# A change to a kernel

A Trainium2 kernel in raw Bass. Each change is traced through the code before it is run; then its result is given, and at the end why.

## The inputs

From the reference program:

~~~python
D_MODEL = 1024
BATCH = 1
SEQ = 512
DEPTH = 2
DEC_BATCH = 8
DEC_SEQ = 8
PAST_LEN = 4096
PAGE_SIZE = 128
N_EVEN = (DEPTH + 1) // 2
N_ODD = DEPTH // 2
CONV_A_DIM = D_MODEL // 2
CONV_A_W = 3
DN_HEADS = 4
DN_HEAD_DIM = (D_MODEL // 2) // DN_HEADS
DN_DIM = DN_HEADS * DN_HEAD_DIM
DN_CONV_W = 4
DN_CHUNK = 64
EVEN_IN = 3 * CONV_A_DIM + 4 * DN_DIM + 2 * DN_HEADS
RET_HEADS = 8
RET_QK_DIM = D_MODEL // RET_HEADS
RET_V_DIM = 2 * D_MODEL // RET_HEADS
RET_CHUNK = 64
ODD_IN = 2 * D_MODEL + 4 * D_MODEL
ROPE_BASE = 10000.0
D_FF = ((-(-8 * D_MODEL // 3) + 255) // 256) * 256
EPS = 1e-6
GN_EPS = 1e-5
kernel_name = "hybrid_conv_deltanet_retention_step"
F32 = jnp.float32
_drawn_inputs = setup_inputs
def setup_inputs(seed: int = 0) -> dict:
    key = jax.random.key(seed)
    ks = jax.random.split(key, 32)
    nrm = lambda k, shape, s: jax.random.normal(k, shape, F32) * s
    dt = jnp.exp(jax.random.uniform(ks[10], (N_EVEN, DN_HEADS), F32, np.log(1e-3), np.log(1e-1)))
    return {
        "x_prompt": nrm(ks[0], (BATCH, SEQ, D_MODEL), 1.0),
        "x_sample": nrm(ks[1], (DEC_BATCH, DEC_SEQ, D_MODEL), 1.0),
        "state_conv_a": nrm(ks[2], (N_EVEN, DEC_BATCH, CONV_A_W - 1, CONV_A_DIM), 1.0),
        "state_conv_qkv": nrm(ks[3], (N_EVEN, DEC_BATCH, DN_CONV_W - 1, 3 * DN_DIM), 1.0),
        "state_delta": nrm(ks[4], (N_EVEN, DEC_BATCH, DN_HEADS, DN_HEAD_DIM, DN_HEAD_DIM), 0.1),
        "state_ret": nrm(ks[5], (N_ODD, DEC_BATCH, RET_HEADS, RET_QK_DIM, RET_V_DIM), 1.0),
        "norm_mix": 1.0 + nrm(ks[6], (DEPTH, D_MODEL), 0.02),
        "norm_ffn": 1.0 + nrm(ks[7], (DEPTH, D_MODEL), 0.02),
        "final_norm": 1.0 + nrm(ks[8], (D_MODEL,), 0.02),
        "even_w_in": nrm(ks[9], (N_EVEN, D_MODEL, EVEN_IN), D_MODEL ** -0.5),
        "even_conv_a": nrm(ks[11], (N_EVEN, CONV_A_W, CONV_A_DIM), CONV_A_W ** -0.5),
        "even_conv_qkv": nrm(ks[12], (N_EVEN, DN_CONV_W, 3 * DN_DIM), DN_CONV_W ** -0.5),
        "even_a_log": jnp.log(jax.random.uniform(ks[13], (N_EVEN, DN_HEADS), F32, 1.0, 16.0)),
        "even_dt_bias": dt + jnp.log(-jnp.expm1(-dt)),
        "even_dn_norm": 1.0 + nrm(ks[14], (N_EVEN, DN_HEAD_DIM), 0.02),
        "even_w_out": nrm(ks[15], (N_EVEN, D_MODEL, D_MODEL), D_MODEL ** -0.5),
        "odd_w_in": nrm(ks[16], (N_ODD, D_MODEL, ODD_IN), D_MODEL ** -0.5),
        "odd_gn_g": 1.0 + nrm(ks[17], (N_ODD, 2 * D_MODEL), 0.02),
        "odd_gn_b": nrm(ks[18], (N_ODD, 2 * D_MODEL), 0.02),
        "odd_w_out": nrm(ks[19], (N_ODD, 2 * D_MODEL, D_MODEL), (2 * D_MODEL) ** -0.5),
        "ffn_w_gate": nrm(ks[20], (DEPTH, D_MODEL, D_FF), D_MODEL ** -0.5),
        "ffn_w_up": nrm(ks[21], (DEPTH, D_MODEL, D_FF), D_MODEL ** -0.5),
        "ffn_w_down": nrm(ks[22], (DEPTH, D_FF, D_MODEL), D_FF ** -0.5),
    }
def setup_inputs(seed=0):
    import zlib
    import numpy as np
    out = dict(_drawn_inputs(seed))
    spreads = {}
    factors = {'norm_ffn': 3.006,
     'final_norm': 2.991,
     'even_dn_norm': 6.645,
     'odd_gn_g': 6.752,
     'odd_gn_b': 6.799}
    for name, (base, spread) in spreads.items():
        noise = np.random.default_rng([zlib.crc32(name.encode()), seed]).standard_normal(out[name].shape)
        drawn = base * np.exp(spread * noise) if base else spread * noise
        out[name] = __import__('jax').numpy.asarray(drawn.astype(out[name].dtype))
    for name, factor in factors.items():
        out[name] = (out[name] * factor).astype(out[name].dtype)
    return out
~~~

## The kernel

This version passes the check below. Parts that the changes do not touch are left out, as marked.

~~~python
from contextlib import ExitStack
import numpy as np
import concourse.bass as bass
from concourse import mybir
F32 = mybir.dt.float32
F32R = mybir.dt.float32r
ALU = mybir.AluOpType
ACT = mybir.ActivationFunctionType
ds = bass.ds
P = 128
D = 1024
KT = D // P
TP = 512
NB, LS = 8, 8
TS = NB * LS
T = TP + TS
HALF = T // 2
FIRST_TOKENS = HALF
NC = TP // P
CA = D // 2
DN_H, DN_D = 4, 128
RET_H, RET_V = 8, 256
# ... lines 23 to 27 left out
WA, WQ = 3, 4
# ... lines 29 to 163 left out
class Steps:
    def __init__(self, sem, names):
        self.sem, self.names, self.at = sem, names, 0
    def done(self, ins, name):
        assert self.names[self.at % len(self.names)] == name, (name, self.names[self.at % len(self.names)])
        self.at += 1
        ins.then_inc(self.sem, 1)
    def wait(self, eng, i, name):
        eng.wait_ge(self.sem, i * len(self.names) + self.names.index(name) + 1)
MASKS = (1, 2, 4, 8, 16, 32, 64)
SQUARE = 32
SPREAD = P // 4
def constants():
    j, i = np.arange(P)[:, None], np.arange(P)[None, :]
    same = (j // LS == i // LS)[:TS, :TS]
    def spread_rows(a):
        rows = np.zeros((P, a.shape[1]))
# ... lines 181 to 184 left out
    ident, ones = (i == j), np.ones((P, P))
# ... lines 186 to 213 left out
ROWS_1 = 72
COL_CONV_A, COL_CONV_Q, COL_DN = ROWS_1, ROWS_1 + WA * 4, ROWS_1 + WA * 4 + WQ * 12
ROWS_2 = WA * 4 + WQ * 12 + 1
# ... lines 217 to 238 left out
def build(nc, x_prompt, x_sample, state_conv_a, state_conv_qkv, state_delta, state_ret, norm_mix, norm_ffn,
# ... lines 240 to 245 left out
    with ctx:
        def sb(stack, name, shape, dt=F32):
            return stack.enter_context(nc.sbuf_tensor(name, [P] + shape, dt))
        def sem(name):
            return ctx.enter_context(nc.semaphore(name))
        x = sb(ctx, "x", [KT, T])
        xn_hi = sb(ctx, "xn_hi", [KT, T], F32R)
# ... lines 253 to 258 left out
        cols = sb(ctx, "cols", [ROWS_1 + ROWS_2])
        eps = sb(ctx, "eps", [2])
        dtb, nega = sb(ctx, "dtb", [DN_H]), sb(ctx, "nega", [DN_H])
        spare = sb(ctx, "spare", [RAW_LAG + 2])
        n_sq, n_ss, n_rs = sb(ctx, "n_sq", [2, T]), sb(ctx, "n_ss", [T]), sb(ctx, "n_rs", [T])
        ident, ones, block = every[:, 0:P], every[:, P:2 * P], every[:, 2 * P:2 * P + NB]
        gather, pair = every[:, 2 * P + NB:2 * P + NB + TS], every[:, 2 * P + NB + TS:]
        y_rs = sb(ctx, "y_rs", [NC + 1])
        out_a, out_q = sb(ctx, "out_a", [4, 2 + 2 * NB]), sb(ctx, "out_q", [3, 4, 3 + 3 * NB])
        acc = ctx.enter_context(nc.psum_tensor("acc", [P, 2, 2, 512], F32))
        mx = ctx.enter_context(nc.psum_tensor("mx", [P, 4, 512], F32))
        with ExitStack() as m:
            n_xf = sb(m, "n_xf", [4, T])
            x_in = sb(m, "x_in", [NC + 1, D])
            rows_1 = sb(m, "rows_1", [P])
            rows_2 = sb(m, "rows_2", [P])
            rows_a = sb(m, "rows_a", [CA])
            rows_q = sb(m, "rows_q", [3 * CA])
        with ExitStack() as m:
# ... lines 278 to 303 left out
            ce = sb(m, "ce", [2 * P + 2 * TS + len(MASKS) * P])
# ... lines 305 to 349 left out
            oyh = sb(m, "oyh", [2, T], F32R)
            oyl = sb(m, "oyl", [2, T], F32R)
# ... lines 352 to 359 stand in the diff
        w_ready = sem("w_ready")
        multiplied = sem("multiplied")
# ... lines 362 to 367 stand in the diff
        q_lo = [sem("norm_lo_even"), sem("norm_lo_odd")]
        q_low = sem("norm_lo_late")
        f_raw = [sem(f"ffn_raw_in_{s}") for s in range(4)]
        f_hi, f_mul, f_x = sem("ffn_w_hi"), sem("ffn_multiplied"), sem("ffn_x_added")
        f_low = [sem("ffn_w_lo_gpsimd"), sem("ffn_w_lo_vector")]
        f_part = sem("ffn_x_part")
        s_sum, r_dve, r_act, r_h, p_dve, p_act, t_dve, t_act, t_pool = (Steps(sem("ffn_" + n), N) for n, N in (
            ("sums", SUMS), ("round_vector", ROUND_DVE), ("round_scalar", ROUND_ACT), ("round_hidden", ROUND_H), ("plain_vector", PLAIN_DVE),
            ("plain_scalar", PLAIN_ACT), ("t_vector", T_DVE), ("t_scalar", T_ACT), ("t_gpsimd", T_POOL)))
        state_in, state_free = sem("state_in"), sem("state_sent")
        ret_in, ret_free = sem("ret_in"), sem("ret_sent")
        rows_turned, rows_copied, rows_sent = sem("rows_turned"), sem("rows_copied"), sem("rows_sent")
        y_norm, y_turned, y_sent = sem("y_scaled"), sem("y_turned"), [sem("y_sent_0"), sem("y_sent_1")]
        y_row_v, y_row_s = sem("y_rows_by_vector"), sem("y_rows_by_scalar")
        e_pe, e_act, e_dve, e_pool = (Steps(sem("even_" + n), N) for n, N in (
            ("tensor", E_PE), ("scalar", E_ACT), ("vector", E_DVE), ("gpsimd", E_POOL)))
        a_pe, a_act, a_dve = (Steps(sem("gates_" + n), N) for n, N in (
            ("tensor", A_PE), ("scalar", A_ACT), ("vector", A_DVE)))
        o_pe, o_act, o_dve, o_pool = (Steps(sem("odd_" + n), N) for n, N in (
            ("tensor", O_PE), ("scalar", O_ACT), ("vector", O_DVE), ("gpsimd", O_POOL)))
        rotary = Steps(sem("odd_rotary"), ROTARY)
# ... lines 389 to 394 stand in the diff
            return ((acc[:, p, 0, 512 - FIRST_TOKENS:512], slice(0, FIRST_TOKENS)),
# ... lines 396 to 404 left out
        def emptied(eng, phase, i, n):
            eng.wait_ge(drained[plan.pair(phase, n)], plan.drained(phase, i, n) + 1)
# ... lines 407 to 410 left out
        def each_chunk(a):
            return a.unsqueeze(1).to_broadcast([P, NC, P])
# ... lines 413 to 418 left out
        O_K, O_Q, O_UNITS = D, 0, (2 * D, 2 * D + P, 4 * D, 4 * D + P)
        def load(sp, phase, i, j, dst, src, slots=1):
# ... lines 421 to 423 left out
            sp.dma_start(dst(raw[:, s, :]), src).then_inc(raw_in[s], 16)
# ... lines 425 to 428 left out
        def split_hi(act, phase, i, j, n=KT, again=False, first=False):
# ... lines 430 to 433 left out
            nc.scalar.activation(w_hi[:, d, 0:n * P], raw[:, s, 0:n * P], ACT.Copy).then_inc(hi_ready, 1)
# ... lines 435 to 447 left out
        def unit(pe, phase, i, j, a=0, b=KT, wait_norm=None, wait_late=None):
# ... lines 449 to 452 left out
            for k in range(a, b):
                hi, lo = w_hi[:, d, k * P:(k + 1) * P], w_lo[:, d, k * P:(k + 1) * P]
                if wait_late is not None:
                    pe.wait_ge(q_hi, wait_late * KT + k + 1)
# ... lines 457 to 460 left out
                pe.wait_ge(q_hi, wait_norm * KT + k + 1)
                for n, (w, mv) in enumerate(((hi, xn_hi), (lo, xn_hi), (hi, xn_lo))):
                    if mv is xn_lo:
                        pe.wait_ge(q_lo[k % 2], (wait_norm * KT + k) // 2 + 1)
# ... lines 465 to 473 left out
        def late_units(pe, norm, one, other):
            unit(pe, one[0], 0, one[1], 0, KT - 2, wait_late=norm)
            norm_sum(pe, norm)
# ... lines 477 to 492 left out
                    ins.then_inc(multiplied, 1)
# ... lines 494 to 500 stand in the diff
                pe.wait_ge(q_ss, ADDED[k] + first)
                for h in range(2):
                    ins = nc.tensor.matmul(mx[:, h, 0:HALF], ones, n_ss[:, h * HALF:(h + 1) * HALF], start=True,
                                           stop=first == KT)
# ... lines 505 to 511 stand in the diff
                ins.then_inc(q_sum if t == KT - 1 else q_ss, 1)
        LN_EXP, SILU = "natural_log_exp_and_others", "silu_and_others"
        def load_table(name):
            nc.scalar.preload_act_table_set(name)
        def square(act, k, t):
            if k in NORM_AFTER:
                emptied(act, *NORM_AFTER[k](t))
            else:
                act.wait_ge(f_x, feed.added(k // 2 - 1, len(WIDTHS) - 1, t))
            if t >= 2:
                act.wait_ge(q_ss, ADDED[k] + t - 1)
            nc.scalar.activation(n_sq[:, t % 2, :], x[:, t, :], ACT.Square).then_inc(q_sq, 1)
        def gain(k, t):
            return cols[:, COL_NORM[k] + t:COL_NORM[k] + t + 1]
        def square_and_scale(act, k, t):
            square(act, k, t)
            nc.scalar.activation(xn_hi[:, t, :], x[:, t, :], ACT.Copy, scale=gain(k, t)).then_inc(q_hi, 1)
        def square_and_weigh(act, k, t):
            square(act, k, t)
            nc.scalar.activation(x[:, t, :], x[:, t, :], ACT.Copy, scale=gain(k, t)).then_inc(y_norm, 1)
        def y_bank(c):
            return acc[:, c - 2, :, :] if c in (2, 3) else mx[:, 2:4, :] if c == 1 else mx[:, 0:2, :]
        def late_low(dve, k, t):
            dve.wait_ge(q_hi, k * KT + t + 1)
# ... lines 536 to 555 stand in the diff
                pool.wait_ge(q_ss, ADDED[k] + t)
                nc.gpsimd.tensor_tensor(n_ss[:, :], n_ss[:, :], n_sq[:, t % 2, :], ALU.add).then_inc(q_ss, 1)
        def low_part(eng, k, t):
            eng.wait_ge(q_hi, k * KT + t + 1)
# ... lines 560 to 582 stand in the diff
            dst = x[:, m, :] if isinstance(m, int) else x[:, m, :].rearrange("p a n -> p (a n)")
            nc.vector.tensor_tensor(dst, pair_view(p), dst, ALU.add).then_inc(drained[p], 1)
# ... lines 585 to 619 left out
        def operand_hi(act, layer, op):
# ... lines 621 to 626 left out
            nc.scalar.activation(ring_hi[:, feed.slot(layer, op), 0:src.shape[1]], src, ACT.Copy).then_inc(f_hi, 1)
# ... lines 628 to 647 left out
        def raw_given_back(sp, layer, m, c=len(WIDTHS) - 1):
# ... lines 649 to 688 left out
        def ffn_tensor(pe, layer):
# ... lines 690 to 694 left out
            def plain(op, unit_, half, low=None):
                r = take(op)
                for j in range(KT // 2):
                    t = half * KT // 2 + j
                    if low is not None:
                        if t == KT - 2:
                            norm_sum(pe, k)
                        pe.wait_ge(q_hi, k * KT + t + 1)
# ... lines 703 to 814 left out
        def ffn_scalar(act, layer, finish):
# ... lines 816 to 819 left out
            def gain_all(t):
                ins = nc.scalar.activation((xg_a, xg_b)[t // 4][:, t % 4, :], x[:, t, :], ACT.Copy, scale=gain(k, t))
                if t % 4 == 3:
                    t_act.done(ins, ("xa", "xb")[t // 4])
            for t in range(KT):
# ... lines 825 to 828 left out
                if t == 3:
                    if layer == 0:
                        act.wait_ge(state_free, 32 * DN_H + 1)
                    else:
                        act.wait_ge(ret_free, 32 * RET_H + 1)
# ... lines 834 to 840 stand in the diff
                waits.wait(act, now, before)
                steps.done(nc.scalar.activation(f_g[:, n, :], f_g[:, n, :], ACT.Silu), name)
            def h_high(steps, waits, now, t, name, before):
                waits.wait(act, now, before)
                steps.done(nc.scalar.activation(h_hi[:, t, :], h_raw[:, t, :], ACT.Copy), name)
            def t_high(which):
                t_dve.wait(act, layer, "T2" if which == 1 else f"T{which}")
                t_act.done(nc.scalar.activation(t_hi[:, which - 1], t_raw[:, which - 1], ACT.Copy),
# ... lines 849 to 865 left out
            def in_round(key):
# ... lines 867 to 870 left out
                if name[:2] == "P1":
                    r_act.done(nc.scalar.activation(acc[:, b, 1, 0:HALF], acc[:, b, 0, 512 - HALF:512], ACT.Copy),
# ... lines 873 to 941 left out
        def ffn_vector(dve, layer):
# ... lines 943 to 977 left out
            t_act.wait(dve, layer, "xb")
# ... lines 979 to 985 stand in the diff
            t_low(2)
# ... lines 987 to 993 left out
            plain(nc.vector.tensor_tensor(f_g[:, 1, :], pair_view(0), n_rs[:, :], ALU.mult), "fg1")
# ... lines 995 to 1038 left out
            def add_to_x(c, m):
                n = (layer * len(WIDTHS) + c) * KT + m + 1
                multiplied_by(dve, layer, feed.down(c, m, 1))
                nc.vector.tensor_tensor(f_g[:, m % 2, :], pair_view(m % 2), n_rs[:, :], ALU.mult).then_inc(f_part, 1)
# ... lines 1043 to 1104 left out
        def odd_scalar(act, phase, i, h, last=False):
# ... lines 1106 to 1141 left out
            o_act.done(nc.scalar.activation(halves(orv[:, :]), mx[:, 2:4, 0:HALF], ACT.Ln, bias=eps[:, 1:2],
                                            scale=1.0 / RET_V), "oln")
# ... lines 1144 to 1152 left out
            for d in range(2):
                o_dve.wait(act, h, f"y{d}")
                o_act.done(nc.scalar.activation(oyh[:, d, :], of[:, d, :], ACT.Copy), f"yh{d}")
            if last:
                for op in range(2):
                    operand_hi(act, 1, op)
                load_table(LN_EXP)
# ... lines 1160 to 1183 left out
        def first_rotary(dve):
            nc.vector.memset(rk[:, TP:], 0.0).then_inc(ret_free, 1)
# ... lines 1186 to 1192 stand in the diff
            dve.wait_ge(s_co, 17)
            dve.wait_ge(s_rqs, 1)
            for n in range(6):
                if n % 3 == 0:
                    emptied(dve, "odd_kq", 0, n // 3)
                turn_step(dve, 0, n)
        def odd_vector(dve, phase, i, h, last=False):
# ... lines 1200 to 1202 left out
            def values(j):
                p = plan.pair(phase, j)
                dve.wait_ge(multiplied, plan.summed(phase, i, j))
                nc.vector.tensor_tensor(va[:, j, 0:TP], pair_view(p)[:, 0:TP], n_rs[:, 0:TP], ALU.mult)
                nc.vector.tensor_tensor(spread(va[:, j, TP:]), pairs(pair_view(p)[:, TP:T]), pairs(n_rs[:, TP:T]),
                                        ALU.mult).then_inc(drained[p], 1)
            def gate_in(d):
                p = plan.pair(phase, 2 + d)
                dve.wait_ge(multiplied, plan.summed(phase, i, 2 + d))
                nc.vector.tensor_tensor(gs[:, d, :], pair_view(p), n_rs[:, :], ALU.mult).then_inc(drained[p], 1)
            nc.vector.tensor_copy(gnw[:, 0, :], cols[:, COL_GN_G:COL_GN_G + 16].rearrange("p (h g) -> p h g", g=2)
                                  [:, ds(h, 1), :].rearrange("p a g -> p (a g)"))
            nc.vector.tensor_copy(gnw[:, 1, :], cols[:, COL_GN_B:COL_GN_B + 16].rearrange("p (h g) -> p h g", g=2)
# ... lines 1216 to 1298 left out
        def copy_conv_rows(p):
            for n in (2 * p, 2 * p + 1):
                nc.scalar.wait_ge(rows_turned, n + 1)
                r = 2 + 2 * NB if n == 0 else 3 + 3 * NB
                nc.scalar.activation(out_rows[0:r, n, :], acc[0:r, p, n % 2, :], ACT.Copy).then_inc(rows_copied, 1)
        def odd_tensor(pe, phase, i, h, last=False):
# ... lines 1305 to 1384 left out
            for r in range(2):
                for j in range(4):
                    rows = slice(j * SPREAD, (j + 1) * SPREAD)
# ... lines 1388 to 1399 left out
        def odd_gpsimd(pool, phase, i, h, last=False):
# ... lines 1401 to 1403 left out
            o_pool.done(nc.gpsimd.tensor_tensor(kdm[:, :, :], kdt[:, NC, :].unsqueeze(1).to_broadcast([P, 2, P]),
                                                pair.unsqueeze(2).to_broadcast([P, 2, P]), ALU.mult), "kdm")
# ... lines 1406 to 1421 left out
                    operand_lo(pool, 1, op)
# ... lines 1423 to 1430 stand in the diff
                     else src.rearrange("(k p) -> k p", p=P))
                sp.dma_start(rows_1[at:at + a.shape[0], :], a).then_inc(s_par, 16)
                at += a.shape[0]
            at = 0
            for src in (even_conv_a, even_conv_qkv, even_dn_norm):
                a = (src[0].rearrange("w (k p) -> (w k) p", p=P) if len(src.shape) == 3 else src)
                sp.dma_start(rows_2[at:at + a.shape[0], :], a).then_inc(s_par, 16)
                at += a.shape[0]
# ... lines 1439 to 1447 stand in the diff
            def even_head(phase, i, h, last=False):
                for j, col in enumerate(E_UNITS):
# ... lines 1450 to 1469 left out
            def odd_head(phase, i, h, last=False):
                for j, col in enumerate(O_UNITS):
# ... lines 1472 to 1480 left out
                for j in range(2):
                    load(sp, phase, i, PLAIN[phase] + j, two_rows, w_oo.rearrange("(r g p) n -> r p g n", g=2, p=P)
# ... lines 1483 to 1488 stand in the diff
            for layer in range(2):
# ... lines 1490 to 1500 left out
            for c in range(NC + 1):
# ... lines 1502 to 1505 left out
                dst = y_prompt[0, c * P:(c + 1) * P, :] if c < NC else y_sample.rearrange("b t d -> (b t) d")
                n = P if c < NC else TS
                sp.dma_start(dst, y_out[0:n, c, :]).then_inc(y_sent[c % 2], 16)
# ... lines 1509 to 1513 left out
        def evacuate_conv(act, phase, i, n, buf):
            p = plan.pair(phase, n)
            act.wait_ge(multiplied, plan.summed(phase, i, n))
            nc.scalar.activation(buf[:, WQ - 1:SQ], pair_view(p)[:, 0:TP], ACT.Copy)
            nc.scalar.activation(sample_pad(buf, WQ - 1, PADQ)[:, :, WQ - 1:], seqs(pair_view(p)[:, TP:T]),
                                 ACT.Copy).then_inc(drained[p], 1)
        def even_scalar(act, phase, i, h, last=False):
            def inverse_root(name, bank, scale):
                e_act.done(nc.scalar.activation(halves(std[:, :]), mx[:, bank:bank + 2, 0:HALF], ACT.Ln,
                                                bias=eps[:, 0:1], scale=scale), name + "_ln")
# ... lines 1524 to 1532 left out
            e_pe.wait(act, h, "rows")
# ... lines 1534 to 1583 left out
            load_table(LN_EXP)
            emptied(act, phase, i, 4)
            e_act.done(nc.scalar.activation(yh[:, 0, :], ca1[:, 0:T], ACT.Copy), "yah")
            for c in range(NC):
                e_pe.wait(act, h, f"u{c}")
                e_act.done(nc.scalar.activation(uu[:, :], mx[:, 1, 256:384], ACT.Copy), f"uu{c}")
                if c == 2:
                    e_pe.wait(act, h, "us")
                    e_act.done(nc.scalar.activation(us_[0:TS, :], mx[0:TS, 2, P:2 * P], ACT.Copy), "us_")
# ... lines 1593 to 1600 left out
            e_act.done(nc.scalar.activation(sq[:, :], oT[:, :], ACT.Square), "o_sq")
# ... lines 1602 to 1604 left out
            e_act.done(nc.scalar.activation(yh[:, 1, :], yf[:, :], ACT.Copy), "ybh")
# ... lines 1606 to 1611 left out
            act.dma_start(delta_p[0, 0][ds(h, 1)].rearrange("a k v -> k (a v)"), s_p[:, :]).then_inc(state_free, 16)
            if not last:
# ... lines 1614 to 1630 stand in the diff
            evacuate_conv(act, "even_kq", 0, 0, cbuf)
            a_dve.wait(act, 0, "ad")
            a_act.done(nc.scalar.activation(g_ab[:, :, :], g_ab[:, :, :], ACT.Abs), "abs")
            a_act.wait(act, 0, "abs")
            a_act.done(nc.scalar.activation(g_ab[:, :, :], g_ab[:, :, :], ACT.Exp, scale=-1.0), "exp")
            act.wait_ge(s_gp, 32)
            a_act.done(nc.scalar.activation(nega[:, :], nega[:, :], ACT.Exp), "nega")
            a_act.wait(act, 0, "exp")
            a_act.done(nc.scalar.activation(g_ab[:, :, :], g_ab[:, :, :], ACT.Ln, bias=1.0), "ln")
            a_act.done(nc.scalar.activation(g_beta[:, :, :], gate[:, :, DN_H:2 * DN_H], ACT.Sigmoid), "beta")
            a_pe.wait(act, 0, "gcum")
            nc.scalar.activation(kdec[:, 0:NC, :], mx[:, 3, 0:NC * DN_H].rearrange("p (c h) -> p c h", h=DN_H),
                                 ACT.Exp)
            a_act.done(nc.scalar.activation(kdec[0:TS, NC, :], mx[0:TS, 3, 16:16 + DN_H], ACT.Exp), "kdec")
            evacuate_conv(act, "even_kq", 0, 1, cbq)
            with act.Fori(0, DN_H - 1) as i:
                even_scalar(act, "even", i, i)
# ... lines 1648 to 1668 stand in the diff
                nc.scalar.activation(y_out[0:n, c, :].rearrange("p (a n) -> p a n", a=2), y_bank(c)[0:n], ACT.Copy,
                                     scale=y_rs[0:n, c:c + 1]).then_inc(y_row_s, 1)
        def even_vector(dve, phase, i, h, last=False):
# ... lines 1672 to 1695 left out
            def beta_of(a, b, n):
                return bh[:, a:b].unsqueeze(2).to_broadcast([P, b - a, n])
            def beta_of_sample(n):
                return bh[0:TS, NC:NC + 1].to_broadcast([TS, n])
# ... lines 1700 to 1817 left out
            step(nc.vector.tensor_tensor(s_s[:, :, :], s_s[:, :, :],
                                         seqs(eg[:, TP:T])[:, :, LS - 1:LS].to_broadcast([P, NB, P]), ALU.mult), "s_dec")
            e_act.wait(dve, h, "o_inv")
            step(nc.vector.scalar_tensor_tensor(out=yf[:, :], in0=oT[:, :], scalar=cols[:, COL_DN:COL_DN + 1],
                                                in1=std[:, :], op0=ALU.mult, op1=ALU.mult), "on")
            emptied(dve, phase, i, 1)
# ... lines 1824 to 1836 left out
                    late_low(dve, 1, t)
        @block_.vector
# ... lines 1839 to 1857 stand in the diff
            step(nc.vector.memset(gate[:, :, :], 0.0), "zero")
            a_pe.wait(dve, 0, "ab_t")
            nc.vector.tensor_copy(gate[:, 0:NC, :], chunks(mx[:, 0, :])[:, :, P - 8:P])
            step(nc.vector.tensor_copy(gate[0:TS, NC, :], mx[0:TS, 1, P - 8:P]), "gate")
            dve.wait_ge(s_gp, 32)
            step(nc.vector.tensor_tensor(g_sp[:, :, :], gate[:, :, 0:DN_H],
                                         dtb[:, :].unsqueeze(1).to_broadcast([P, NC + 1, DN_H]), ALU.add), "sum")
# ... lines 1865 to 1868 left out
            step(nc.vector.tensor_scalar(nega[:, :], nega[:, :], -1.0, None, ALU.mult), "neg")
            step(nc.vector.tensor_tensor(g_g[:, :, :], g_rl[:, :, :],
                                         nega[:, :].unsqueeze(1).to_broadcast([P, NC + 1, DN_H]), ALU.mult), "g")
# ... lines 1872 to 1890 left out
            odd_vector(dve, "odd_end", 0, RET_H - 1, last=True)
# ... lines 1892 to 1898 stand in the diff
                                        y_rs[:, c:c + 1], None, ALU.mult).then_inc(y_row_v, 1)
        def even_tensor(pe, phase, i, h, last=False):
# ... lines 1901 to 1966 left out
            e_act.wait(pe, h, "q_sq")
# ... lines 1968 to 2025 left out
            if last:
                emptied(pe, phase, i, 3)
# ... lines 2028 to 2032 left out
            for half in range(2):
                rows = slice(half * TS // 2, (half + 1) * TS // 2)
                ins = mm(mx[:, 2 + half, :], kd[rows, NC, :], um[rows, 4 * half:4 * half + 4, :])
# ... lines 2036 to 2044 left out
        def _(pe):
            pe.wait_ge(s_zero, 1)
# ... lines 2047 to 2064 stand in the diff
                n = 2 * NB
                nc.tensor.transpose(mx[:, 1, t * n:(t + 1) * n], rows_a[0:n, t * P:(t + 1) * P], ident[0:n, 0:n])
            for t in range(12):
# ... lines 2068 to 2078 stand in the diff
            unit(pe, "even_kq", 0, 1, 1, 6)
            a_dve.wait(pe, 0, "g")
            pe.wait_ge(s_ce, 16)
# ... lines 2082 to 2097 left out
            def turn(c, first, last):
                n = P if c < NC else TS
                for t in range(first, last):
                    pe.wait_ge(y_norm, t + 1)
                    ins = nc.tensor.transpose(y_bank(c)[0:n, t // 4, (t % 4) * P:(t % 4 + 1) * P],
                                              x[:, t, c * P:c * P + n], ident)
                return ins
            for c in range(3):
                if c == 2:
# ... lines 2107 to 2113 stand in the diff
                ins = nc.tensor.matmul(acc[0:n, 1, 0, c:c + 1], n_sq[:, (KT - 1) % 2, c * P:c * P + n], ones[:, 0:1],
                                       start=False, stop=True)
# ... lines 2116 to 2122 stand in the diff
        def even_gpsimd(pool, phase, i, h, last=False):
# ... lines 2124 to 2139 left out
            nc.gpsimd.tensor_tensor(chunks(dm[:, 0:TP]), chunks(gr[:, 0:TP]),
                                    gcum[:, 0:NC, ds(h, 1)].to_broadcast([P, NC, P]), ALU.subtract)
            step(nc.gpsimd.tensor_tensor(dm[:, TP:T], gr[:, TP:T],
                                         gcum[:, NC, ds(h, 1)].to_broadcast([P, TS]), ALU.subtract), "df")
# ... lines 2144 to 2164 left out
            e_pool.done(nc.gpsimd.tensor_tensor(um[0:TS, :, :], us_[0:TS, :].unsqueeze(1).to_broadcast([TS, NB, P]),
                                                block[0:TS, :].unsqueeze(2).to_broadcast([TS, NB, P]), ALU.mult), "um")
# ... lines 2167 to 2173 left out
        def _(pool):
            for n, free in enumerate((w_ready,) * RAW_LAG + (state_free,)):
# ... lines 2176 to 2183 stand in the diff
                even_gpsimd(pool, "even", i, i)
            even_gpsimd(pool, "even_end", 0, DN_H - 1, last=True)
# ... lines 2186 to 2190 left out
_INS = ["x_prompt", "x_sample", "state_conv_a", "state_conv_qkv", "state_delta", "state_ret", "norm_mix", "norm_ffn",
        "final_norm", "even_w_in", "even_conv_a", "even_conv_qkv", "even_a_log", "even_dt_bias", "even_dn_norm",
        "even_w_out", "odd_w_in", "odd_gn_g", "odd_gn_b", "odd_w_out", "ffn_w_gate", "ffn_w_up", "ffn_w_down"]
_OUTS = [(1, TP, D), (NB, LS, D), (1, 1, WA - 1, CA), (1, 1, WQ - 1, 3 * CA), (1, 1, DN_H, DN_D, DN_D),
         (1, 1, RET_H, P, RET_V), (1, NB, WA - 1, CA), (1, NB, WQ - 1, 3 * CA), (1, NB, DN_H, DN_D, DN_D),
         (1, NB, RET_H, P, RET_V)]
def kernel(**inputs):
# ... lines 2198 to 2207 left out
    for n, shape in enumerate(_OUTS):
# ... lines 2209 to 2211 left out
    return tuple(r.results[0][f"out_{n}"] for n in range(len(_OUTS)))
~~~

## The check

Each version is built for the chip and then run in the instruction-level simulator with its race detector on. The run must end, and the outputs must be finite and agree with the reference within bounds. A version can fail by a data race, a semaphore race, a deadlock, NaN or inf, wrong values, a read of memory that it has not written, or a refusal by the build. The simulator fills memory that was never written with NaN and refuses most reads of bytes that still belong to an earlier tile. The race detector takes semaphore waits and drains, with what follows from them, as order. Queue order serves between TensorE's matmuls and transposes, except in the row-tile case below; on another engine it does not order a compute instruction's write after an earlier compute instruction's read, whatever the distance. It also counts as data races, when nothing orders them, two engines on one PSUM bank and 32-partition quadrant, reads included; two matmuls from different row tiles of one tiling mode into one bank and quadrant; and two Pool instructions in which different Q7 cores both read or both write the same 16 partitions, the cores being counted from each operand's start partition. A wait on an engine's compute instruction covers its earlier compute instructions. Most reads of SBUF or PSUM bytes last written under another tensor's name are refused, padding included.

## Change 1, to the kernel above

~~~diff
--- before.py
+++ after.py
@@ -352,8 +352,8 @@
         with ExitStack() as m:
             y_pad = sb(m, "y_pad", [5 * T])
             y_out = sb(m, "y_out", [NC + 1, D])
-        s_every, s_in, s_par, s_a, s_q, s_gp, s_ce = (sem(n) for n in (
-            "every_in", "x_in_landed", "rows_in", "rows_a_in", "rows_q_in", "gate_params_in", "even_consts_in"))
+        s_every, s_par, s_a, s_q, s_gp, s_ce = (sem(n) for n in (
+            "every_in", "rows_in", "rows_a_in", "rows_q_in", "gate_params_in", "even_consts_in"))
         s_co, s_ch = sem("odd_consts_in"), sem("head_decays_in")
         raw_in = [sem(f"raw_in_{s}") for s in range(4)]
         hi_ready = sem("w_hi_ready")
@@ -362,6 +362,9 @@
         drained = [sem("drained_0"), sem("drained_1")]
         s_setup_t, s_setup_c = sem("setup_transposed"), sem("setup_copied")
         s_eps = sem("constants_set")
+        s_x = [sem(f"x_chunk_{c}_landed") for c in range(NC + 1)]
+        s_rows_t, s_cols = sem("norm_rows_transposed"), sem("gains_set")
+        x_sq, x_ln, x_rs, x_wide = sem("x_squares"), sem("x_logs"), sem("x_roots"), sem("x_roots_by_token")
         s_zero = sem("zeros_set")
         q_sq, q_ss, q_sum, q_std, q_rs, q_xf, q_hi = (sem("norm_" + n) for n in (
             "squared", "added", "summed", "log", "inverse", "scaled", "hi"))
@@ -389,6 +392,7 @@
         s_rqs, s_gate = sem("rqs_zero"), sem("odd_gate_1")
         block_ = ctx.enter_context(nc.Block())
         zeros = xn_hi[:, :, :].rearrange("p k n -> p (k n)")[:, 0:512]
+        x_junk = n_xf[:, :, :].rearrange("p k n -> p (k n)")[:, 0:2 * D].rearrange("p (k n) -> p k n", k=2)
         def pair_view(p):
             return acc[:, p, :, :].rearrange("p a n -> p (a n)")[:, 512 - FIRST_TOKENS:512 - FIRST_TOKENS + T]
         def parts(p):
@@ -494,7 +498,7 @@
         NORM_AFTER = {0: lambda m: ("x", 0, m), 1: lambda m: ("even_end", 0, PLAIN["even_end"] + m),
                       3: lambda m: ("odd_end", 0, PLAIN["odd_end"] + m)}
         POOLED = (0, KT, KT, KT, KT - 1)
-        ADDED = (0, KT - 1, 2 * KT - 1, 3 * KT - 1, 4 * KT - 1)
+        ADDED = (0, 0, KT, 2 * KT, 3 * KT)
         def norm_sum(pe, k):
             first = POOLED[k]
             if first:
@@ -505,7 +509,7 @@
                 if first == KT:
                     ins.then_inc(q_sum, 1)
             for t in range(first, KT):
-                pe.wait_ge(q_sq, k * KT + t + 1)
+                pe.wait_ge(q_sq, (k - 1) * KT + t + 1)
                 for h in range(2):
                     ins = nc.tensor.matmul(mx[:, h, 0:HALF], ones, n_sq[:, t % 2, h * HALF:(h + 1) * HALF],
                                            start=t == 0, stop=t == KT - 1)
@@ -536,20 +540,14 @@
             nc.vector.scalar_tensor_tensor(out=xn_lo[:, t, :], in0=x[:, t, :], scalar=gain(k, t),
                                            in1=xn_hi[:, t, :].bitcast(F32), op0=ALU.mult,
                                            op1=ALU.subtract).then_inc(q_low, 1)
-        def norm_scalar(act, k, late=False):
-            if not late:
-                load_table(LN_EXP)
-            act.wait_ge(q_sum, k + 1)
+        def norm_scalar(act, k):
+            act.wait_ge(q_sum, k)
             nc.scalar.activation(halves(n_rs[:, :]), mx[:, 0:2, 0:HALF], ACT.Ln, bias=eps[:, 0:1],
                                  scale=1.0 / D).then_inc(q_std, 1)
-            act.wait_ge(q_std, k + 1)
+            act.wait_ge(q_std, k)
             nc.scalar.activation(n_rs[:, :], n_rs[:, :], ACT.Exp, scale=-0.5).then_inc(q_rs, 1)
-            if not late:
-                for t in range(KT):
-                    act.wait_ge(q_xf, k * KT + t + 1)
-                    nc.scalar.activation(xn_hi[:, t, :], n_xf[:, t % 4, :], ACT.Copy).then_inc(q_hi, 1)
         def add_square(pool, k, t):
-            pool.wait_ge(q_sq, k * KT + t + 1)
+            pool.wait_ge(q_sq, (k - 1) * KT + t + 1)
             if t == 0:
                 nc.gpsimd.tensor_copy(n_ss[:, :], n_sq[:, 0, :]).then_inc(q_ss, 1)
             else:
@@ -560,23 +558,17 @@
             engine = nc.gpsimd if t % 2 else nc.vector
             engine.tensor_tensor(xn_lo[:, t, :], n_xf[:, t % 4, :], xn_hi[:, t, :].bitcast(F32),
                                  ALU.subtract).then_inc(q_lo[t % 2], 1)
-        def norm_gpsimd(pool, k):
-            for t in range(1, KT, 2):
-                low_part(pool, k, t)
-        def norm_vector(dve, k, last=False):
-            dve.wait_ge(q_rs, k + 1)
-            for t in range(KT):
-                if not last and t >= 4:
-                    dve.wait_ge(q_lo[t % 2], (k * KT + t - 4) // 2 + 1)
-                dst = yT[:, t, :] if last else n_xf[:, t % 4, :]
-                nc.vector.scalar_tensor_tensor(out=dst, in0=x[:, t, :], scalar=gain(k, t), in1=n_rs[:, :], op0=ALU.mult,
-                                               op1=ALU.mult).then_inc(y_norm if last else q_xf, 1)
-                if not last and t % 2 == 1:
-                    low_part(dve, k, t - 1)
-            if not last:
-                dve.wait_ge(q_xf, (k + 1) * KT)
-                for n in range(2):
-                    dve.wait_ge(q_lo[n], (k + 1) * KT // 2)
+        def x_scaled(dve, t):
+            emptied(dve, "x", 0, t)
+            if t >= 4:
+                dve.wait_ge(q_lo[t % 2], (t - 4) // 2 + 1)
+            nc.vector.scalar_tensor_tensor(out=n_xf[:, t % 4, 0:TP], in0=x[:, t, 0:TP], scalar=gain(0, t),
+                                           in1=mx[:, 3, :], op0=ALU.mult, op1=ALU.mult)
+            nc.vector.scalar_tensor_tensor(out=n_xf[:, t % 4, TP:T], in0=x[:, t, TP:T], scalar=gain(0, t),
+                                           in1=mx[:, 0, TP - TS:TP], op0=ALU.mult, op1=ALU.mult).then_inc(q_xf, 1)
+        def x_high(act, t):
+            act.wait_ge(q_xf, t + 1)
+            nc.scalar.activation(xn_hi[:, t, :], n_xf[:, t % 4, :], ACT.Copy).then_inc(q_hi, 1)
         def add_to_x(dve, phase, i, n, m):
             p = plan.pair(phase, n)
             dve.wait_ge(multiplied, plan.summed(phase, i, n))
@@ -834,7 +826,7 @@
                         act.wait_ge(rows_sent, 16 * 8)
                 for done in ((), (), (), (0,), (1, 2), (3, 4), (5, 6), (7,))[t]:
                     gain_all(done)
-            norm_scalar(act, k, late=True)
+            norm_scalar(act, k)
             load_table(SILU)
             operand_hi(act, layer, 6)
             def silu(steps, waits, now, n, name, before):
@@ -979,7 +971,7 @@
             t_step(nc.vector.tensor_tensor(T3, n2(xg_b), n2(xg_a), ALU.subtract), "T3")
             t_step(nc.vector.tensor_tensor(T2, n2(xg_b), T1, ALU.subtract), "T2")
             t_step(nc.vector.tensor_tensor(T4, n1(xg_b), T2, ALU.subtract), "T4")
-            dve.wait_ge(q_rs, k + 1)
+            dve.wait_ge(q_rs, k)
             multiplied_by(dve, layer, 1)
             plain(nc.vector.tensor_tensor(f_g[:, 0, :], pair_view(0), n_rs[:, :], ALU.mult), "fg0")
             t_low(3)
@@ -1186,7 +1178,7 @@
             nc.vector.memset(va[:, :, TP:], 0.0)
             nc.vector.memset(rqs[:, :, :], 0.0).then_inc(s_rqs, 1)
             dve.wait_ge(s_co, 16)
-            dve.wait_ge(q_rs, 3)
+            dve.wait_ge(q_rs, 2)
             for n in range(2):
                 ins = nc.vector.tensor_tensor(co[:, n, :], co[:, n, :], n_rs[:, :], ALU.mult)
             ins.then_inc(s_co, 1)
@@ -1423,8 +1415,9 @@
         @block_.sync
         def _(sp):
             sp.dma_start(every[:, :], c_every).then_inc(s_every, 16)
-            sp.dma_start(x_in[:, 0:NC, :], x_prompt[0].rearrange("(c p) d -> p c d", p=P)).then_inc(s_in, 16)
-            sp.dma_start(x_in[0:TS, NC, :], x_sample.rearrange("b t d -> (b t) d")).then_inc(s_in, 16)
+            sp.dma_start(x_in[0:TS, NC, :], x_sample.rearrange("b t d -> (b t) d")).then_inc(s_x[NC], 16)
+            for c in range(NC):
+                sp.dma_start(x_in[:, c, :], x_prompt[0, c * P:(c + 1) * P, :]).then_inc(s_x[c], 16)
             at = 0
             for src in (norm_mix, norm_ffn, final_norm, odd_gn_g, odd_gn_b):
                 a = (src.rearrange("l (k p) -> (l k) p", p=P) if len(src.shape) == 2
@@ -1439,9 +1432,6 @@
             load(sp, "ab", 0, 0, by_kt(), wcol(w_e, EVEN_IN - P))
             sp.dma_start(rows_a[0:2 * NB, :], state_conv_a[0].rearrange("b w c -> (b w) c")).then_inc(s_a, 16)
             sp.dma_start(rows_q[0:3 * NB, :], state_conv_qkv[0].rearrange("b w c -> (b w) c")).then_inc(s_q, 16)
-            sp.dma_start(ce[:, :], c_even).then_inc(s_ce, 16)
-            sp.dma_start(dtb[:, :], even_dt_bias[0].partition_broadcast(P)).then_inc(s_gp, 16)
-            sp.dma_start(nega[:, :], even_a_log[0].partition_broadcast(P)).then_inc(s_gp, 16)
             def even_rows(phase, i, j, h):
                 load(sp, phase, i, PLAIN[phase] + j, two_rows, w_eo.rearrange("(g r p) n -> r p g n", g=2, p=P)
                      [ds(h, 1), :, :, j * 512:(j + 1) * 512].rearrange("a p g n -> p (a g) n"))
@@ -1483,6 +1473,9 @@
                          [ds(h, 1), :, :, j * 512:(j + 1) * 512].rearrange("a p g n -> p (a g) n"))
             load(sp, "even_kq", 0, 0, by_kt(), wcol(w_e, E_K))
             load(sp, "even_kq", 0, 1, by_kt(), wcol(w_e, E_Q))
+            sp.dma_start(ce[:, :], c_even).then_inc(s_ce, 16)
+            sp.dma_start(dtb[:, :], even_dt_bias[0].partition_broadcast(P)).then_inc(s_gp, 16)
+            sp.dma_start(nega[:, :], even_a_log[0].partition_broadcast(P)).then_inc(s_gp, 16)
             with sp.Fori(0, DN_H - 1) as i:
                 even_head("even", i, i)
             even_head("even_end", 0, DN_H - 1, last=True)
@@ -1614,17 +1607,34 @@
                 ahead(split_hi, act, phase, i, 9)
         @block_.scalar
         def _(act):
-            for t in range(1, KT, 2):
+            def x_tile(t):
                 act.wait_ge(multiplied, plan.summed("x", 0, t))
                 nc.scalar.activation(x[:, t, 0:TP], acc[:, 1, 0, :], ACT.Copy)
                 nc.scalar.activation(x[:, t, TP:T], acc[:, 1, 1, 0:TS], ACT.Copy).then_inc(drained[1], 1)
+            load_table(LN_EXP)
             act.wait_ge(s_eps, 1)
+            for n, c in enumerate((NC,) + tuple(range(NC))):
+                rows = TS if c == NC else P
+                act.wait_ge(s_x[c], 16)
+                nc.scalar.activation(x_junk[0:rows, n % 2, :], x_in[0:rows, c, :], ACT.Square,
+                                     accum_out=y_rs[0:rows, c:c + 1]).then_inc(x_sq, 1)
+            act.wait_ge(x_sq, NC + 1)
+            nc.scalar.activation(y_rs[:, :], y_rs[:, :], ACT.Ln, bias=eps[:, 0:1], scale=1.0 / D).then_inc(x_ln, 1)
+            act.wait_ge(x_ln, 1)
+            nc.scalar.activation(y_rs[:, :], y_rs[:, :], ACT.Exp, scale=-0.5).then_inc(x_rs, 1)
+            x_tile(1)
             split_hi(act, "ab", 0, 0)
+            x_tile(3)
+            x_tile(5)
+            x_high(act, 0)
+            x_tile(7)
+            x_high(act, 1)
             split_hi(act, "even_kq", 0, 0)
+            x_high(act, 2)
+            x_high(act, 3)
             split_hi(act, "even_kq", 0, 1)
-            for t in range(KT):
-                square(act, 0, t)
-            norm_scalar(act, 0)
+            for t in range(4, KT):
+                x_high(act, t)
             act.wait_ge(multiplied, plan.summed("ab", 0, 0))
             nc.scalar.activation(yf[:, :], pair_view(1), ACT.Copy).then_inc(drained[1], 1)
             split_hi(act, "even", 0, 0)
@@ -1648,21 +1658,21 @@
             even_scalar(act, "even_end", 0, DN_H - 1, last=True)
             ffn_scalar(act, 0, square_and_scale)
             act.dma_start(co[:, :, :], c_odd.rearrange("p (a n) -> p a n", a=2)).then_inc(s_co, 16)
-            norm_scalar(act, 2, late=True)
+            norm_scalar(act, 2)
             evacuate_odd(act, "odd_kq", 0, 0, ka, kb, P ** -0.5)
             evacuate_odd(act, "odd_kq", 0, 1, qa, qb, 1.0)
             with act.Fori(0, RET_H - 1) as i:
                 odd_scalar(act, "odd", i, i)
             odd_scalar(act, "odd_end", 0, RET_H - 1, last=True)
             ffn_scalar(act, 1, square_and_weigh)
-            act.wait_ge(q_sum, 5)
+            act.wait_ge(q_sum, 4)
             nc.scalar.activation(y_rs[:, 0:NC], acc[:, 1, 0, 0:NC], ACT.Ln, bias=eps[:, 0:1], scale=1.0 / D)
             nc.scalar.activation(y_rs[0:TS, NC:NC + 1], acc[0:TS, 1, 0, NC:NC + 1], ACT.Ln, bias=eps[0:TS, 0:1],
                                  scale=1.0 / D).then_inc(q_std, 1)
-            act.wait_ge(q_std, 5)
+            act.wait_ge(q_std, 4)
             nc.scalar.activation(y_rs[:, 0:NC], y_rs[:, 0:NC], ACT.Exp, scale=-0.5)
             nc.scalar.activation(y_rs[0:TS, NC:NC + 1], y_rs[0:TS, NC:NC + 1], ACT.Exp, scale=-0.5).then_inc(q_rs, 1)
-            act.wait_ge(q_rs, 5)
+            act.wait_ge(q_rs, 4)
             for c in (1, 3, NC):
                 act.wait_ge(y_turned, c + 1)
                 n = P if c < NC else TS
@@ -1839,19 +1849,41 @@
         def _(dve):
             nc.vector.memset(w_hi[:, 0, 0:P].bitcast(F32), 0.0)
             nc.vector.memset(zeros.bitcast(F32), 0.0).then_inc(s_zero, 1)
+            nc.vector.memset(y_rs[:, :], float(D))
             nc.vector.memset(eps[:, 0:1], EPS)
             nc.vector.memset(eps[:, 1:2], GN_EPS).then_inc(s_eps, 1)
-            for t in range(0, KT, 2):
+            def x_tile(t):
                 dve.wait_ge(multiplied, plan.summed("x", 0, t))
                 nc.vector.tensor_copy(x[:, t, 0:TP], acc[:, 0, 0, :])
                 nc.vector.tensor_copy(x[:, t, TP:T], acc[:, 0, 1, 0:TS]).then_inc(drained[0], 1)
+            x_tile(0)
+            x_tile(2)
+            dve.wait_ge(s_rows_t, 1)
+            nc.vector.tensor_copy(cols[:, :], mx[:, 0, 0:ROWS_1 + ROWS_2]).then_inc(s_cols, 1)
+            dve.wait_ge(s_cols, 1)
+            dve.wait_ge(x_wide, 1)
+            x_scaled(dve, 0)
+            x_tile(4)
+            x_scaled(dve, 1)
+            x_tile(6)
+            low_part(dve, 0, 0)
+            x_scaled(dve, 2)
+            x_scaled(dve, 3)
+            low_part(dve, 0, 2)
+            x_scaled(dve, 4)
+            x_scaled(dve, 5)
+            low_part(dve, 0, 4)
+            x_scaled(dve, 6)
+            x_scaled(dve, 7)
+            low_part(dve, 0, 6)
             dve.wait_ge(s_setup_t, 1)
-            nc.vector.tensor_copy(cols[:, :], mx[:, 0, 0:ROWS_1 + ROWS_2])
             nc.vector.tensor_copy(pre_a[:, :, :].rearrange("p t n -> p (t n)"), mx[:, 1, 0:4 * 2 * NB])
             nc.vector.tensor_copy(pre_q[:, :, :, :].rearrange("p k t n -> p (k t n)"), mx[:, 2, 0:12 * 3 * NB])\
                 .then_inc(s_setup_c, 1)
             dve.wait_ge(s_setup_c, 1)
-            norm_vector(dve, 0)
+            dve.wait_ge(q_xf, KT)
+            for n in range(2):
+                dve.wait_ge(q_lo[n], KT // 2)
             def step(ins, name):
                 a_dve.done(ins, name)
                 a_dve.wait(dve, 0, name)
@@ -1892,7 +1924,7 @@
             dve.wait_ge(ret_free, 32 * RET_H + 1)
             dve.wait_ge(rows_sent, 16 * 8)
             ffn_vector(dve, 1)
-            dve.wait_ge(q_rs, 5)
+            dve.wait_ge(q_rs, 4)
             for c in (0, 2):
                 dve.wait_ge(y_turned, c + 1)
                 nc.vector.tensor_scalar(y_out[:, c, :].rearrange("p (a n) -> p a n", a=2), y_bank(c),
@@ -2047,18 +2079,27 @@
             for n, width in enumerate((HALF,) * 16 + (512,) * 8 + (P,) * 8 + (320,) * 8 + (256,) * 8):
                 nc.tensor.matmul(mx[:, n % 4, 0:width], w_hi[:, 0, 0:P], zeros[:, 0:width], start=True, stop=True)
             pe.wait_ge(s_every, 16)
-            pe.wait_ge(s_in, 32)
+            for c in range(NC + 1):
+                pe.wait_ge(s_x[c], 16)
             for t in range(KT):
                 p = t % 2
+                if t == 4:
+                    pe.wait_ge(s_par, 16 * 8)
+                    nc.tensor.transpose(mx[:, 0, 0:ROWS_1], rows_1[0:ROWS_1, :], ident[0:ROWS_1, 0:ROWS_1])
+                    nc.tensor.transpose(mx[:, 0, ROWS_1:ROWS_1 + ROWS_2], rows_2[0:ROWS_2, :],
+                                        ident[0:ROWS_2, 0:ROWS_2]).then_inc(s_rows_t, 1)
+                    pe.wait_ge(x_rs, 1)
+                    for c in range(NC):
+                        nc.tensor.matmul(mx[:, 3, c * P:(c + 1) * P], y_rs[:, c:c + 1].to_broadcast([P, P]), ident,
+                                         start=True, stop=True)
+                    nc.tensor.matmul(mx[:, 0, TP - TS:TP], y_rs[0:TS, NC:NC + 1].to_broadcast([TS, P]),
+                                     ident[0:TS, 0:TS], start=True, stop=True).then_inc(x_wide, 1)
                 if t >= 2:
                     pe.wait_ge(drained[p], plan.drained("x", 0, t))
                 for c in range(NC):
                     nc.tensor.transpose(acc[:, p, 0, c * P:(c + 1) * P], x_in[:, c, t * P:(t + 1) * P], ident)
                 nc.tensor.transpose(acc[:, p, 1, 0:TS], x_in[0:TS, NC, t * P:(t + 1) * P], ident[0:TS, 0:TS])\
                     .then_inc(multiplied, 1)
-            pe.wait_ge(s_par, 16 * 8)
-            nc.tensor.transpose(mx[:, 0, 0:ROWS_1], rows_1[0:ROWS_1, :], ident[0:ROWS_1, 0:ROWS_1])
-            nc.tensor.transpose(mx[:, 0, ROWS_1:ROWS_1 + ROWS_2], rows_2[0:ROWS_2, :], ident[0:ROWS_2, 0:ROWS_2])
             pe.wait_ge(s_a, 16)
             pe.wait_ge(s_q, 16)
             for t in range(4):
@@ -2068,11 +2109,10 @@
                 n = 3 * NB
                 ins = nc.tensor.transpose(mx[:, 2, t * n:(t + 1) * n], rows_q[0:n, t * P:(t + 1) * P], ident[0:n, 0:n])
             ins.then_inc(s_setup_t, 1)
-            pe.wait_ge(s_setup_c, 1)
-            norm_sum(pe, 0)
             two_units(pe, 0, ("ab", 0), ("even_kq", 0))
             unit(pe, "even_kq", 0, 1, 0, 1)
             emptied(pe, "ab", 0, 0)
+            pe.wait_ge(s_setup_c, 1)
             for c in range(NC):
                 nc.tensor.transpose(mx[:, 0, c * P:(c + 1) * P], yf[:, c * P:(c + 1) * P], ident)
             a_pe.done(nc.tensor.transpose(mx[0:TS, 1, 0:P], yf[:, TP:T], ident), "ab_t")
@@ -2107,7 +2147,7 @@
                     pe.wait_ge(f_x, feed.added(1, len(WIDTHS) - 1, KT - 2))
                 turn(c, 0, KT - 1)
             pe.wait_ge(q_ss, ADDED[4] + KT - 1)
-            pe.wait_ge(q_sq, 5 * KT)
+            pe.wait_ge(q_sq, 4 * KT)
             for c in range(NC + 1):
                 n = P if c < NC else TS
                 nc.tensor.matmul(acc[0:n, 1, 0, c:c + 1], n_ss[:, c * P:c * P + n], ones[:, 0:1], start=True, stop=False)
@@ -2116,7 +2156,7 @@
             ins.then_inc(q_sum, 1)
             for c in range(3):
                 turn(c, KT - 1, KT).then_inc(y_turned, 1)
-            pe.wait_ge(q_std, 5)
+            pe.wait_ge(q_std, 4)
             turn(3, 0, KT).then_inc(y_turned, 1)
             pe.wait_ge(y_row_v, 1)
             turn(NC, 0, KT).then_inc(y_turned, 1)
@@ -2176,8 +2216,11 @@
                 nc.gpsimd.memset(spare[:, n:n + 1], 0.0).then_inc(free, 1)
             split_lo(pool, "ab", 0, 0)
             split_lo(pool, "even_kq", 0, 0)
+            low_part(pool, 0, 1)
+            low_part(pool, 0, 3)
             split_lo(pool, "even_kq", 0, 1)
-            norm_gpsimd(pool, 0)
+            low_part(pool, 0, 5)
+            low_part(pool, 0, 7)
             split_lo(pool, "even", 0, 0)
             pool.wait_ge(s_ce, 16)
             with pool.Fori(0, DN_H - 1) as i:
~~~

### Trace

1. Hunks in order.
- Semaphores: `s_in` goes. Added are `s_x` (five), `s_rows_t`, `s_cols`, `x_sq`, `x_ln`, `x_rs` and `x_wide`. `x_junk` is a view of 2*D floats of `n_xf`.
- `ADDED` becomes (0, 0, 8, 16, 24). Waits on `q_sq`, `q_sum`, `q_std` and `q_rs` drop by one norm.
- `norm_scalar` loses its early branch. `norm_gpsimd` and `norm_vector` go, and `x_scaled` and `x_high` come in; these read `mx` banks 3 and 0.
- Sync: x is loaded by chunk, and `ce`, `dtb` and `nega` load later.
- Scalar: squares with `accum_out` into `y_rs`, then Ln, Exp, and interleaved `x_tile`, `split_hi` and `x_high`.
- Vector: `y_rs` memset, `x_tile`, the `cols` copy from `mx` bank 0, `x_scaled`, `low_part`.
- Tensor: at t == 4, row transposes into bank 0, broadcast matmuls into bank 3 and bank 0 columns 448:512. `norm_sum(pe, 0)` goes.
- GpSimd: `low_part` calls interleaved.

2. Counters. Norm 0 no longer increments `q_sq`, `q_ss`, `q_sum`, `q_std` or `q_rs`. For k = 1 `add_square` waits for `q_sq` t+1, and `square` at t = 2 waits for `ADDED[1] + 1` = 1. `norm_sum(pe, 1)` waits for `q_ss` at 0 + 8. For k = 2 the base is 8. The old base of 7 for k = 1 came from the seven `q_ss` increments in `norm_sum(pe, 0)`, which is now gone. For k = 4, `4 * KT` on `q_sq` and 4 on `q_sum`, `q_std` and `q_rs` are the counts of norms 1 to 4. `first_rotary` needs norm 2, so `q_rs` 2. `q_hi` still gets 8 from `x_high`, and `q_lo` four per parity. These counts are consistent.

3. Does `y_rs` hold written, correct data? `nc.vector.memset(y_rs[:, :], float(D))` precedes the `s_eps` increment, and ACT waits `s_eps` before its accumulators write columns. Rows 64 to 127 of column 4 keep 1024, so Ln gives about 0 and Exp about 1. ACT waits `x_sq` >= 5, then `x_ln`, then signals `x_rs`. `x_in` rows 0:64 of chunk 4 are read only as `[0:rows]`. Each chunk has its own semaphore at 16. `x_junk` takes 2048 of the 2304 floats per partition in `n_xf`; it is never read. DVE writes `n_xf` only after `x_wide`, which follows `x_rs`. The reuse of junk slot 0 at n = 0, 2, 4 is write after write on one in-order engine, with no reader.

4. Broadcast values. The stationary operand `y_rs[:, c:c + 1].to_broadcast([P, P])` against `ident` gives out[m, n] = y_rs[n, c], so bank 3 holds the roots by token. The sample part is 64 wide at 448:512 of bank 0. `TP - TS` = 448. The row transposes occupy columns 0 to 72+61 = 133. The bytes are disjoint, and no group accumulates, so the clearing of bits in bank 0 harms no sum.

5. Who else is on bank 0 around the last broadcast matmul? On PE at t == 4:
`nc.tensor.transpose(mx[:, 0, ROWS_1:...` with `.then_inc(s_rows_t, 1)`, then `pe.wait_ge(x_rs, 1)`, four matmuls into bank 3, then the matmul into `mx[:, 0, TP - TS:TP]` with `x_wide`.
On DVE: `dve.wait_ge(s_rows_t, 1)`, then `nc.vector.tensor_copy(cols[:, :], mx[:, 0, 0:ROWS_1 + ROWS_2]).then_inc(s_cols, 1)`, then `dve.wait_ge(s_cols, 1)` and `dve.wait_ge(x_wide, 1)`.
The copy is released by `s_rows_t`, the instant after which PE is free to go on. Is the PE write ordered after the copy? `s_cols` is waited on only by DVE. PE's only wait between is `x_rs`, signalled by ACT's Exp; ACT reached that through `s_eps`, `s_x`, `x_sq` and `x_ln`. The only DVE event in that chain is `s_eps`, raised at the start of the DVE stream. PE's earlier waits on `drained` at t = 2 and 3 reach only tiles 0 and 1. So nothing orders the copy before the PE write.
Is the write ordered before the copy? The copy precedes the `x_wide` wait in the DVE stream, so no.
Both touch bank 0 on all four quadrants. The Trainium skill's PSUM page says a TensorE write and a VectorE read in one bank and quadrant collide even at disjoint columns, and asks for a guard by bank. The check counts this as a data race. This is a real unordered pair.

6. Deadlock. ACT: squares and roots come before `x_tile(1)`, so PE at t = 4 gets `x_rs`; tiles 0 to 3 are drained by DVE 0, 2 and ACT 1, 3. `x_tile(3)` needs PE t = 3, which needs drained tile 1. DVE: `x_scaled(0)` needs `x_wide`, then `x_tile(4)` frees PE t = 6. ACT `x_high(0)` comes after `x_tile(5)` and needs `q_xf` 1, available without ACT. `x_high(1)` follows `x_tile(7)`; DVE gives `x_scaled(1)` and `x_tile(6)` before `low_part(dve, 0, 0)`, whose `q_hi` 1 is given. `x_scaled(5)` waits `q_lo[1]` >= 1 from the pool after two `split_lo` calls, whose hi parts come before `x_high(2)`. No cycle appears in the printed lines; the bodies of `split_hi` and `split_lo` are left out.

7. Other PSUM sharing. DVE reads of banks 3 and 0 in `x_scaled` follow `x_wide`; PE's next writes to `mx` go to banks 1 and 2 in setup, and bank 0 is next written after `pe.wait_ge(s_setup_c, 1)`, which follows all `x_scaled`. ACT touches only `acc` pair 1 here, and DVE `acc` pair 0. Rewriting `n_xf[t % 4]` at t >= 4 waits `q_lo`, which follows `q_hi` of the same tile, so both readers are covered. Each `x_scaled` instruction has one PSUM input. `xn_hi` tile 0, read as `zeros` by the warm-up, is rewritten only after `x_wide`.

8. Weighing. The numbers and counters look right, and no cycle is found. The unordered pair of step 5 exists on every schedule, since the order is missing from the semaphore graph; a detector that works from waits should report it during setup. The forecast is a data race on PSUM bank 0 between the `cols` copy on DVE and the sample broadcast matmul on PE.

Verdict before the run: it fails with a data race (chance of passing: 7 in 100).

### Result

The version failed with a data race.

~~~text
RaceCondition: Single-core race (core 0)
WRITE(n_xf) without proper synchronization with prior op WRITE(n_xf) which is Activation instruction #1, but this WRITE is only synchronized with Activation instructions through #0.
Prior Instruction I-812 : ACT Activation wait:S[x_chunk_4_landed]>=16 out=[dt.float32@n_xf_set:[[2304, 64], [1, 1024]], dt.float32@y_rs_set+4:[[5, 64], [1, 1]]] in=[dt.float32@x_in_set+4096:[[5120, 64], [1, 1024]], 0, 1, 0] func=ActivationFunctionType.Square  update:S[x_squares]++1
Current Instruction I-816 : ACT Activation wait:S[x_chunk_1_landed]>=16 out=[dt.float32@n_xf_set:[[2304, 128], [1, 1024]], dt.float32@y_rs_set+1:[[5, 128], [1, 1]]] in=[dt.float32@x_in_set+1024:[[5120, 128], [1, 1024]], 0, 1, 0] func=ActivationFunctionType.Square  update:S[x_squares]++1
~~~

## Trying a fix

The prior write, I-812, is the Square of chunk 4 (n = 0); the current one, I-816, is that of chunk 1 (n = 2). Both write `x_junk[0:rows, n % 2, :]` at slot 0 of `n_xf`. Change 1 added that loop, whose only wait is `s_x[c]`, raised by a DMA. Per the message, I-816 is synchronized with Activation instructions only through #0, while I-812 is #1. Step 3 wrongly accepted queue order here. A repair must complete Square n - 2 before Square n: `x_sq` at n - 1 does so for n = 2, 3 and 4 and keeps two slots. The missing order of step 5 also stands: PE's matmul into bank 0 needs `s_cols`, placed after the bank 3 matmuls.

~~~diff
--- before.py
+++ after.py
@@ -1617,4 +1617,6 @@
                 rows = TS if c == NC else P
                 act.wait_ge(s_x[c], 16)
+                if n >= 2:
+                    act.wait_ge(x_sq, n - 1)
                 nc.scalar.activation(x_junk[0:rows, n % 2, :], x_in[0:rows, c, :], ACT.Square,
                                      accum_out=y_rs[0:rows, c:c + 1]).then_inc(x_sq, 1)
@@ -2093,4 +2095,5 @@
                         nc.tensor.matmul(mx[:, 3, c * P:(c + 1) * P], y_rs[:, c:c + 1].to_broadcast([P, P]), ident,
                                          start=True, stop=True)
+                    pe.wait_ge(s_cols, 1)
                     nc.tensor.matmul(mx[:, 0, TP - TS:TP], y_rs[0:TS, NC:NC + 1].to_broadcast([TS, P]),
                                      ident[0:TS, 0:TS], start=True, stop=True).then_inc(x_wide, 1)
~~~

Each reuse of a junk slot now follows the completion of its previous writer, and the broadcast into bank 0 follows the `cols` copy. Neither wait closes a cycle: `x_sq` counts earlier Squares, and DVE reaches the copy through tiles 0 and 2 and `s_rows_t`, all issued by PE before the new wait. The risk left is a further fault in the interleaved setup, or one resting on left-out lines such as the memory overlaps. Counters and bank users otherwise recount well. Chance of passing: 81 in 100.

The patched version passed the check.

The run confirms that with both waits the check passes; the patched version was not run on a chip. The bank 0 wait cures a missing order that the printed code shows, though no run tested either hunk alone. The `x_sq` wait satisfies the detector for junk that nobody reads. Given up are a Square's start before the one two trips back is done, and the sample matmul's overlap with the `cols` copy. No other printed place needs the same mend.

## Why change 1 failed

The rule that decides the case is the check's: without a wait, queue order on ACT does not order a write after an earlier write, even when nobody reads the bytes. It comes from the message. Before the change, the squares of norm 0 alternated between two slots of `n_sq`, and `square` waited on `q_ss` from t = 2 on.

The junk is never read, and ACT is strict FIFO by the Trainium skill's page on the TensorEngine, so for that pair likely only the checker objects. Bank 0 differs: no run reported it, but the PSUM page calls such an overlap a collision on the chip. There `pe.wait_ge(s_setup_c, 1)` before `norm_sum(pe, 0)` used to hold PE behind the `cols` copy.

The trace in hindsight. The verdict of a data race was right, but the forecast named another cause: steps 5 and 8 rested it on bank 0, while the run stopped on `n_xf`. Step 3 is false where "write after write on one in-order engine, with no reader" closed the very pair reported. Step 1 is loose where it has `x_high` read `mx`: only `x_scaled` reads banks 3 and 0, and `x_high` reads `n_xf`. Step 5's gap is real in the printed code and the patched version closes it with `pe.wait_ge(s_cols, 1)`; that it fails alone is not run. Step 6 is loose where it has `q_xf` 1 "available without ACT": `x_scaled(0)` waits for `x_wide`, which needs `x_rs` from ACT; that Exp stands earlier in the ACT stream, so no cycle follows. Step 6 also leaned on left-out `split_hi` and `split_lo` bodies; the patched version ran to its end, which settles its deadlock doubt, and its pass bears out the counter recount of step 2.

To carry over. When an ACT instruction writes bytes that an earlier ACT instruction wrote, discarded results included, check that a wait or an explicit drain, or what follows from them, puts the completion of the earlier write first; under this checker neither queue order nor the absence of a reader closes it. Separately, check that a new PE write into a PSUM bank is ordered in the same way against every other engine's access to that bank in the same quadrant, even at disjoint columns.
